# A change to a kernel

A Trainium2 kernel in raw Bass. Each change is traced through the code before it is run; then its result is given, and at the end why.

## The inputs

From the reference program:

~~~python
D_MODEL = 4096
BATCH = 1
SEQ = 256
DEPTH = 1
DEC_BATCH = 1
DEC_SEQ = 32
PAST_LEN = 512
CHUNK = 64
QBLK = 128
HD = 128
H_A = D_MODEL // (2 * HD)
KV_A = 2
H_IDX = 16
D_IDX = 64
TOPK_MAX = 256
H_B = D_MODEL // (4 * HD)
D_A = H_A * HD
D_B = H_B * 2 * HD
D_MIX = D_A + D_B
COL_SIZES = (H_A * HD, KV_A * HD, KV_A * HD, D_A, H_IDX * D_IDX, D_IDX, H_IDX,
             H_B * 2 * HD, H_B * 2 * HD, H_B * 2 * HD, D_B)
SPLIT_POINTS = tuple(int(v) for v in np.cumsum(COL_SIZES)[:-1])
N_COLS = int(sum(COL_SIZES))
ALPHA = (2.0 * DEPTH) ** 0.25
BETA = (8.0 * DEPTH) ** -0.25
LN_EPS = 1e-5
kernel_name = 'hybrid_dsa_diffattn_stream_encoder_step'
F32 = jnp.float32
_drawn_inputs = setup_inputs
def setup_inputs(seed: int = 0) -> dict:
    key = jax.random.key(seed)
    ks = jax.random.split(key, 20)
    nrm = jax.random.normal
    return {
        'x_prompt': nrm(ks[0], (BATCH, SEQ, D_MODEL), F32),
        'x_sample': nrm(ks[1], (DEC_BATCH, DEC_SEQ, D_MODEL), F32),
        'cache_a_k': nrm(ks[2], (DEPTH, DEC_BATCH, PAST_LEN, KV_A, HD), F32),
        'cache_a_v': nrm(ks[3], (DEPTH, DEC_BATCH, PAST_LEN, KV_A, HD), F32),
        'cache_a_kidx': nrm(ks[4], (DEPTH, DEC_BATCH, PAST_LEN, D_IDX), F32),
        'cache_b_k': nrm(ks[5], (DEPTH, DEC_BATCH, PAST_LEN, H_B, 2, HD), F32),
        'cache_b_v': nrm(ks[6], (DEPTH, DEC_BATCH, PAST_LEN, H_B, 2 * HD), F32),
        'c_prompt': nrm(ks[7], (BATCH, D_MODEL), F32),
        'c_sample': nrm(ks[8], (DEC_BATCH, D_MODEL), F32),
        'w_ada': nrm(ks[9], (DEPTH, D_MODEL, 3 * D_MODEL), F32) * D_MODEL ** -0.5,
        'b_ada': nrm(ks[10], (DEPTH, 3 * D_MODEL), F32) * 0.02,
        'w_in': nrm(ks[11], (DEPTH, D_MODEL, N_COLS), F32) * D_MODEL ** -0.5,
        'w_out': nrm(ks[12], (DEPTH, D_MIX, D_MODEL), F32) * (D_MIX ** -0.5) * BETA,
        'lam_q1': nrm(ks[13], (DEPTH, HD), F32) * 0.1,
        'lam_k1': nrm(ks[14], (DEPTH, HD), F32) * 0.1,
        'lam_q2': nrm(ks[15], (DEPTH, HD), F32) * 0.1,
        'lam_k2': nrm(ks[16], (DEPTH, HD), F32) * 0.1,
        'subln_g': 1.0 + 0.02 * nrm(ks[17], (DEPTH, 2 * HD), F32),
        'ln_g': 1.0 + 0.02 * nrm(ks[18], (DEPTH, D_MODEL), F32),
        'ln_b': 0.02 * nrm(ks[19], (DEPTH, D_MODEL), F32),
    }
def setup_inputs(seed=0):
    import zlib
    import numpy as np
    out = dict(_drawn_inputs(seed))
    spreads = {}
    factors = {'lam_q1': 64.0,
     'lam_k1': 64.0,
     'lam_q2': 5.695,
     'lam_k2': 6.214,
     'subln_g': 32.439,
     'ln_g': 7.835,
     'ln_b': 7.842,
     'cache_a_k': 3.077,
     'cache_a_v': 2.764}
    for name, (base, spread) in spreads.items():
        noise = np.random.default_rng([zlib.crc32(name.encode()), seed]).standard_normal(out[name].shape)
        drawn = base * np.exp(spread * noise) if base else spread * noise
        out[name] = __import__('jax').numpy.asarray(drawn.astype(out[name].dtype))
    for name, factor in factors.items():
        out[name] = (out[name] * factor).astype(out[name].dtype)
    return out
~~~

## The kernel

This version passes the check below. Parts that the changes do not touch are left out, as marked.

~~~python
from contextlib import ExitStack
import concourse.bass as bass
from concourse import mybir
F32 = mybir.dt.float32
F32R = mybir.dt.float32r
ALU = mybir.AluOpType
ACT = mybir.ActivationFunctionType
AX = mybir.AxisListType
P = 128
D = 4096
KC = D // P
NP, NSMP, PAST = 256, 32, 512
T = NP + NSMP
# ... lines 14 to 18 left out
H_A, H_B, H_IDX, D_IDX = 16, 8, 16, 64
# ... lines 20 to 26 left out
C_QA, C_KA, C_VA, C_GA = 0, 2048, 2304, 2560
C_QI, C_KI, C_WI = 4608, 5632, 5696
C_QB, C_KB, C_VB, C_GB = 5712, 7760, 9808, 11856
TW = 1024
# ... lines 31 to 37 stand in the diff
G_OUT = G_GATE + 2 * D // 512
G_END = G_OUT + D // 256
CH_A, CH_B, CH_OUT = 4, 7, 4
UA = H_A // 2
def build(nc, x_prompt, x_sample, cache_a_k, cache_a_v, cache_a_kidx, cache_b_k, cache_b_v, c_prompt,
# ... lines 43 to 45 left out
    with ctx:
        def sb(name, shape, dt=F32):
            return ctx.enter_context(nc.sbuf_tensor(name, shape, dt))
        def sem(name):
            return ctx.enter_context(nc.semaphore(name))
        WS = sb("WS", [P, 4 * TW])
        WH = sb("WH", [P, 4 * TW], F32R)
        WL = sb("WL", [P, 4 * TW], F32R)
        XH = sb("XH", [P, KC, T], F32R)
        XL = sb("XL", [P, KC, T], F32R)
        O = sb("O", [P, KC, T])
        ATT = sb("ATT", [P, 12 * TW])
        ident = sb("ident", [P, P])
        modT = sb("modT", [P, 3 * KC, 2])
# ... lines 60 to 63 left out
        small = sb("small", [P, 64])
        o = [0]
        def att(n):
            o[0] += n
# ... lines 68 to 93 stand in the diff
        WN = sb("WN", [P, 3, H_IDX])
# ... lines 95 to 101 left out
        R01 = ATT[:, 0:8 * TW].rearrange("p (t c) -> p t c", t=2)
# ... lines 103 to 109 stand in the diff
        CN = sb("CN", [P, 3, 3])
        M = [ctx.enter_context(nc.psum_tensor(f"M{i}", [P, 512], F32)) for i in range(2)]
        L = [ctx.enter_context(nc.psum_tensor(f"L{i}", [P, 512], F32)) for i in range(2)]
        S = ctx.enter_context(nc.psum_tensor("S", [P, 1024], F32))
        U = [ctx.enter_context(nc.psum_tensor(f"U{i}", [P, 512], F32)) for i in range(2)]
        full = [sem(f"tile_loaded{i}") for i in range(8)]
        hi_done, lo_done, used = sem("hi_done"), sem("lo_done"), sem("tile_used")
        main_done, main_free = sem("main_done"), sem("main_free")
        ada_free = sem("ada_free")
        mini_done, mod_done = sem("mod_transposed"), sem("mod_done")
# ... lines 120 to 122 left out
        h_done, split_hi, split_lo = sem("h_done"), sem("split_hi"), sem("split_lo")
# ... lines 124 to 129 left out
        lg_done, mx_done, ex_done, pr_done = sem("logits"), sem("maxima"), sem("exps"), sem("probs")
        tr_done, pt_done, at_done = sem("probs_transposed"), sem("probsT_out"), sem("diffT_out")
        pv_done, sq_done, rn_done, on_done = sem("pv"), sem("squares"), sem("rms"), sem("o_normed")
        ot_done, ov_done = sem("o_transposed"), sem("o_stored")
        natk_done, natk_out, natv_done, natv_out = sem("natk"), sem("natk_out"), sem("natv"), sem("natv_out")
        gx_done, gh_done, gm_done = sem("gate_copied"), sem("gate_tanh"), sem("gated")
        yt_out, yn_done, r_done = sem("yT_out"), sem("y_transposed"), sem("residual_added")
# ... lines 137 to 147 stand in the diff
            else:
# ... lines 149 to 158 stand in the diff
                sp.dma_start(WS[:, s * TW:(s + 1) * TW].rearrange("p (k c) -> p k c", k=KT)[:, :, 0:width],
                             src).then_inc(full[s], 16)
            def load_idx(t):
                src = w_in[0].rearrange("(k p) n -> p k n", p=P)[:, t * KT:(t + 1) * KT]
# ... lines 163 to 165 left out
            def group(g, load):
                for t in range(GT):
                    sp.wait_ge(lo_done, tile0(g) + t + LEAD + 1)
                    load(t)
                    yield t
            def run(steps, inserts={}):
# ... lines 172 to 179 stand in the diff
            sp.dma_start(SST[0:2, :], subln_g.rearrange("b (k p) -> (b k) p", p=P)).then_inc(const_in, 16)
            for j, v in enumerate((lam_q1, lam_k1, lam_q2, lam_k2)):
                sp.dma_start(LAMV[:, j, :], v[0].partition_broadcast(P)
# ... lines 183 to 212 stand in the diff
                kd = cache_a_kidx[0, 0].rearrange("(b p) d -> p b d", p=P)
                sp.dma_start(KIC[:, :, 0:D_IDX], kd).then_inc(kidx_in, 16)
                sp.dma_start(KIC[:, :, D_IDX:P], kd).then_inc(kidx_in, 16)
                sp.wait_ge(mini_done, ADA_G)
# ... lines 217 to 220 left out
            def store_rows(src, dst_p, dst_s, col, done, ready, n):
                sp.wait_ge(ready, n)
                sp.dma_start(dst_p.rearrange("(t p) c -> p t c", p=P)[:, :, bass.ds(col, 256)],
                             src[:, 0:TT, :]).then_inc(done, 16)
                sp.dma_start(dst_s[:, bass.ds(col, 256)], src[0:NSMP, 2 if src is KO else 6, :]).then_inc(done, 16)
# ... lines 226 to 243 left out
            def load_kc(h, col):
                src = cache_b_k[0, 0].rearrange("(b p) h m d -> p b (h m d)", p=P)
                sp.dma_start(KCb[:, :, :], src[:, :, bass.ds(col, 256)]).then_inc(kc_in, 16)
            def load_vc(h, col):
                sp.wait_ge(pv_done, UA + h)
# ... lines 249 to 284 stand in the diff
                dst = y_p[0][j * P:(j + 1) * P, :] if j < 2 else y_s[0]
# ... lines 286 to 293 left out
        def _(gp):
            n = [0]
            def link(ins):
                n[0] += 1
                ins.then_inc(pch, 1)
                gp.wait_ge(pch, n[0])
# ... lines 300 to 308 left out
            link(gp.memset(CN[:, 0, :], 1.0 / 256))
# ... lines 310 to 315 stand in the diff
                         allow_small_or_imprecise_dtypes=True))
# ... lines 317 to 325 stand in the diff
                i.then_inc(h_done, 1)
            def rms(h, c):
                gp.wait_ge(sq_done, h + 1)
# ... lines 329 to 342 left out
        def _(ac):
# ... lines 344 to 349 left out
            def ada_tile(g, t):
                n = g * KC + t
                ac.wait_ge(full[t % 8], 16 * (g * (KC // 8) + t // 8 + 1))
                if not (isinstance(g, int) and n < 4):
                    ac.wait_ge(used, n - 3)
                to_hi(n, t % 8, t % 4)
# ... lines 356 to 381 left out
            def ada_rows(g):
                ac.wait_ge(used, (g + 1) * KC)
                if not isinstance(g, int) or g > 0:
                    ac.wait_ge(mini_done, g)
                ac.activation(MROW[0:4, 0:512], M[0][0:4, :], ACT.Copy)
                ac.activation(MROW[0:4, 512:1024], M[1][0:4, :], ACT.Copy).then_inc(ada_free, 1)
            XSTEP = {**{2 + b: (0, b) for b in range(8)}, **{14 + b: (1, b) for b in range(8)},
                     **{24 + b: (2, b) for b in range(8)}}
            for t in range(KC):
                if t + LEAD < KC:
                    ada_tile(0, t + LEAD)
                else:
                    ada_tile(1, t + LEAD - KC)
# ... lines 395 to 407 stand in the diff
                else:
                    idx_tile(t + LEAD - KC)
            ada_rows(ADA_G - 1)
            def split_x(k, base):
                ac.activation(XH[:, k, :], O[:, k, :], ACT.Copy).then_inc(split_hi, 1)
# ... lines 413 to 419 left out
            def run(steps, inserts={}):
                for t in steps:
                    if t in inserts:
                        inserts[t]()
# ... lines 424 to 435 left out
            def idx_heads(j, hh):
                m = 4 * j + hh
                ac.wait_ge(rel_done, m + 1)
                if not (isinstance(j, int) and m == 0):
# ... lines 440 to 452 stand in the diff
                ac.wait_ge(idx_done, 1)
                ac.activation(KWN[:, 0:2, :], U[0][:, 0:160].rearrange("p (t c) -> p t c", t=2), ACT.Copy)
                ac.activation(KWN[0:NSMP, 2, :], U[0][0:NSMP, 160:240], ACT.Copy).then_inc(idx_out, 1)
# ... lines 456 to 482 left out
            def pt_out(u, n):
# ... lines 484 to 486 left out
                ac.activation(PTS[:, 0:4, :], S[:, 0:256].rearrange("p (b q) -> p b q", b=4), ACT.Copy)
# ... lines 488 to 498 stand in the diff
                ac.activation(ON[:, 1, :], U[0][:, 256:512], ACT.Copy, scale=RN[:, 1:2])
                ac.activation(ON[0:32, 2, :], U[1][0:32, 0:256], ACT.Copy, scale=RN[0:32, 2:3]).then_inc(on_done, 1)
# ... lines 501 to 525 left out
            def gate_in(g):
# ... lines 527 to 532 stand in the diff
                ac.wait_ge(main_free, 2 * g + 2)
                ac.activation(GH[:, :, :], GX[:, :, :], ACT.Tanh, scale=0.5).then_inc(gh_done, 1)
# ... lines 535 to 559 left out
        def _(ve):
# ... lines 561 to 568 left out
            def link(ins):
                k_[0] += 1
                ins.then_inc(vch, 1)
                ve.wait_ge(vch, base[0] + k_[0])
# ... lines 573 to 610 left out
            link(ve.memset(DB[0:64, P + 192:P + 256], FAR))
# ... lines 612 to 621 stand in the diff
                    to_lo(n, (t + LEAD) % 8, (t + LEAD) % 4)
# ... lines 623 to 632 stand in the diff
                    to_lo(n, (t + LEAD) % 8, (t + LEAD) % 4)
# ... lines 634 to 640 stand in the diff
            def group(g, last=False, first=False):
                for t in range(GT):
                    s = (t + LEAD) % 4
                    if t + LEAD < GT or not last:
                        to_lo(tile0(g) + t + LEAD, s, s, 144 if first and t + LEAD < GT else 256)
                    yield t
            def run(steps, inserts={}):
                for t in steps:
                    if t in inserts:
                        inserts[t]()
# ... lines 651 to 695 left out
            def at_out(h):
                ve.wait_ge(pt_done, UA + h + 1)
                ve.tensor_tensor(ATS[:, 0:4, :], PTS[:, 0:4, 0:32], PTS[:, 0:4, 32:64], ALU.subtract)
                ve.tensor_tensor(ATS[0:32, 4, :], PTS[0:32, 4, 0:32], PTS[0:32, 4, 32:64], ALU.subtract).then_inc(at_done, 1)
            def oa_out(u):
                ve.wait_ge(pv_done, u + 1)
                ve.tensor_scalar(O[:, bass.ds(2 * u, 2), 0:NP], U[0][:, :].rearrange("p (a b) -> p a b", a=2), 1.0, None, ALU.mult)
                ve.tensor_scalar(O[:, bass.ds(2 * u, 2), NP:T], U[1][:, 0:64].rearrange("p (a b) -> p a b", a=2), 1.0,
                                 None, ALU.mult).then_inc(ov_done, 1)
            def ob_out(h):
                ve.wait_ge(ot_done, h + 1)
                for c in range(2):
# ... lines 708 to 720 stand in the diff
                link(ve.tensor_scalar(WN[0:NSMP, 2, :], KWN[0:NSMP, 2, 64:80], H_IDX ** -0.5, None, ALU.mult))
# ... lines 722 to 760 left out
            def head(g, h, attn, proj):
                u = UA + h - 1
# ... lines 763 to 772 stand in the diff
                link(ve.scalar_tensor_tensor(GX, GH, 1.0, GX, ALU.add, ALU.mult))
                oc = O[:, bass.ds(2 * j, 2), :]
                ve.scalar_tensor_tensor(oc, GX, 0.5, oc, ALU.mult, ALU.mult).then_inc(gm_done, 1)
# ... lines 776 to 784 left out
            ve.wait_ge(ov_done, UA + H_B - 1)
            head(G_GATE, H_B, "B", False)
# ... lines 787 to 799 stand in the diff
                        ve.wait_ge(yn_done, 2 * k)
# ... lines 801 to 804 left out
            def residual(k):
                for c in range(2):
# ... lines 807 to 810 left out
                    ins = ve.scalar_tensor_tensor(R2[0:32, cols], R2[0:32, cols], ALPHA, U[c][0:32, 256:384], ALU.mult, ALU.add)
# ... lines 812 to 814 left out
                for t in range(3):
                    rows = P if t < 2 else NSMP
                    src = R01[:, t] if t < 2 else R2
                    ins = ve.bn_stats(STA[0:rows, t, bass.ds(k, 1), :].rearrange("p a b -> p (a b)"), src[0:rows, bass.ds(k * 256, 256)])
                mark(ins)
# ... lines 820 to 842 stand in the diff
                rows = P if t < 2 else NSMP
                i = ve.bn_aggr(MV[0:rows, 2 * t:2 * t + 2], STA[0:rows, t, :, :].rearrange("p a b -> p (a b)"))
            i.then_inc(mx_done, 1)
# ... lines 846 to 859 left out
        def _(pe):
# ... lines 861 to 930 left out
            def group(g, **kw):
                for t in range(GT):
                    tile(g, t, **kw)
                    yield t
            def run(steps, inserts={}):
                for t in steps:
                    if t in inserts:
                        inserts[t]()
# ... lines 939 to 993 left out
            def logits_b(h):
# ... lines 995 to 1000 stand in the diff
                    pe.matmul(L[m][:, P:3 * P], QT[:, m, P:NP], k[:, 0:NP], start=True, stop=True).then_inc(lg_done, 1)
# ... lines 1002 to 1038 left out
            def o_turn(h):
                pe.wait_ge(on_done, h + 1)
                for c in range(2):
                    for j in range(2):
# ... lines 1043 to 1048 stand in the diff
            run(group(1), {0: idx_nat, 2: idx_cache, 4: lambda: kc_turn(cka_in, 16, 0)})
# ... lines 1050 to 1070 left out
            def head(g, h, attn, proj):
# ... lines 1072 to 1077 left out
                run(group(g + 1), {
# ... lines 1079 to 1081 left out
                    4: (lambda: (pe.wait_ge(natk_out, h + 2) if proj else None, pv_b(h - 1))) if b else
# ... lines 1083 to 1096 stand in the diff
                    pe.wait_ge(r_done, 2 * k)
                else:
                    pe.wait_ge(on_done, H_B)
                for c in range(2):
# ... lines 1101 to 1110 stand in the diff
          "ln_b"]
# ... lines 1112 to 1128 left out
~~~

## The check

Each version is built for the chip and then run in the instruction-level simulator with its race detector on. The run must end, and the outputs must be finite and agree with the reference within bounds. A version can fail by a data race, a semaphore race, a deadlock, NaN or inf, wrong values, a read of memory that it has not written, or a refusal by the build. The simulator fills memory that was never written with NaN and refuses most reads of bytes that still belong to an earlier tile. The race detector takes semaphore waits and drains, with what follows from them, as order. Queue order serves between TensorE's matmuls and transposes, except in the row-tile case below; on another engine it does not order a compute instruction's write after an earlier compute instruction's read, whatever the distance. It also counts as data races, when nothing orders them, two engines on one PSUM bank and 32-partition quadrant, reads included; two matmuls from different row tiles of one tiling mode into one bank and quadrant; and two Pool instructions in which different Q7 cores both read or both write the same 16 partitions, the cores being counted from each operand's start partition. A wait on an engine's compute instruction covers its earlier compute instructions. Most reads of SBUF or PSUM bytes last written under another tensor's name are refused, padding included.

## Change 1, to the kernel above

~~~diff
--- before.py
+++ after.py
@@ -31,7 +31,14 @@
 KT = 4
 GT = KC // KT
 LEAD = 4
-ADA_G = 3 * D // TW
+ADA_G = 2 * D // TW
+GCG = D // 256
+GLOAD0, GUSE0 = (5, 8, 10, 12, 14, 16, 18, 20), (7, 9, 11, 13, 15, 17, 19, 21)
+GLOAD, GUSE = (0, 3, 6, 9, 12, 14, 16, 19), (2, 5, 8, 11, 13, 15, 18, 21)
+QLOAD, QUSE = (0, 3), (2, 5)
+QUADS = 4
+SPLIT_STEPS = tuple(range(16, 32, 2))
+GN = 2 * KT
 N_ADA = ADA_G * KC
 G_IDX, G_QI, G_KA, G_VA, G_QA, G_B = 0, 1, 5, 6, 7, 15
 G_GATE = G_B + 3 * H_B
@@ -68,26 +75,29 @@
             return slice(o[0] - n, o[0])
         PRs, PSs, QTs, KTs, Vs = att(768), att(SK), att(2 * T), att(2 * KVC), att(7 * 256)
         PTs, PT1s, PTSs, ATSs, VTs = att(512), att(256), att(320), att(160), att(2 * T)
-        KOs, ONs, JKs, KCs, DAs, _, DBs = att(768), att(768), att(256), att(1024), att(928), att(512), att(928)
+        KOs, ONs, KCs, DAs, _, DBs = att(768), att(768), att(1024), att(928), att(768), att(928)
         assert o[0] <= 12 * TW
         v3 = lambda s, a: ATT[:, s].rearrange("p (a b) -> p a b", a=a)
         PR, PS, QT, KTb, V = v3(PRs, 2), ATT[:, PSs], v3(QTs, 2), v3(KTs, 2), v3(Vs, 7)
         PT, PT1, PTS, ATS, VT = ATT[:, PTs], ATT[:, PT1s], v3(PTSs, 5), v3(ATSs, 5), v3(VTs, 2)
-        KO, ON, JK, KCb = v3(KOs, 3), v3(ONs, 3), ATT[:, JKs], v3(KCs, 4)
+        KO, ON, KCb = v3(KOs, 3), v3(ONs, 3), v3(KCs, 4)
         DB, DA = ATT[:, DBs], ATT[:, DAs]
         KIC = v3(slice(KOs.start, KOs.start + 512), 4)
         KWN = v3(slice(ONs.start, ONs.start + 240), 3)
         WTI = ATT[:, ONs.start + 256:ONs.start + 256 + T]
-        GX, GH = v3(slice(DAs.start, DAs.start + 2 * T), 2), v3(slice(DAs.start + 2 * T, DAs.start + 4 * T), 2)
-        assert DAs.start + 4 * T <= DBs.start
+        GX, GH = v3(slice(KCs.start, KCs.start + 2 * T), 2), v3(slice(KOs.start, KOs.start + 2 * T), 2)
+        GW = ATT[:, DAs.start:DAs.start + TW].rearrange("p (k c) -> p k c", k=KT)
+        GA = v3(slice(DAs.start + TW, DAs.start + TW + 512), 2)
+        assert DAs.start + TW + 512 <= DBs.start and DAs.start >= 8 * TW
         WSb = ATT[:, 0:4 * TW]
         XST = ATT[:, 4 * TW:8 * TW]
         MROW = ATT[:, 8 * TW:9 * TW]
         o[0] = 9 * TW
         LAMV = v3(att(512), 4)
         CST, CT1 = v3(att(256), 2), v3(att(256), 2)
-        SCF = ATT[:, att(2 * KC)].rearrange("p (k r) -> p k r", r=2)
-        BT = ATT[:, att(6 * KC)].rearrange("p (k r) -> p k r", r=2)
+        SCF = sb("SCF", [P, KC, 2])[:, :, :]
+        BT = sb("BT", [P, 3 * KC, 2])[:, :, :]
+        ones = sb("ones", [P, 2])
         BST, SST = ATT[:, att(P)], ATT[:, att(P)]
         assert o[0] <= DBs.start
         SC = sb("SC", [P, KC, 4], F32R)
@@ -103,7 +113,7 @@
         LNB = ATT[:, 8 * TW:12 * TW]
         OF = O[:, :, :].rearrange("p a b -> p (a b)")
         R2, LNG, YT = OF[:, 0:D], OF[:, D:2 * D], OF[:, 2 * D:2 * D + 2 * T].rearrange("p (a b) -> p a b", a=2)
-        STA = sb("STA", [P, 3, 16, 6])
+        STA = OF[:, 2 * D + 2 * T:2 * D + 2 * T + 288].rearrange("p (t g s) -> p t g s", t=3, g=16)
         NM, SM, RS = small[:, 0:5], small[:, 5:10], small[:, 10:15]
         SQ, RN, TOP8 = small[:, 15:18], small[:, 18:21], small[:, 21:29]
         MV, RSTD, NMR = small[:, 32:38], small[:, 44:47], small[:, 47:50]
@@ -137,11 +147,18 @@
         r_in, r2_in, lng_in, lnb_in = sem("x_rows_in"), sem("x_sample_in"), sem("ln_g_in"), sem("ln_b_in")
         st_k, st_v, st_i, st_y = sem("k_stored"), sem("v_stored"), sem("kidx_stored"), sem("y_stored")
         rstd_done, ln_mid, ln_fin = sem("rstd"), sem("ln_normed"), sem("ln_out")
-        cprep_pe, lam_sums, nmr_done, sq_step = sem("vectors_turned"), sem("lambda_sums"), sem("mean_over_std"), sem("square_step")
+        cprep_pe, lam_sums, nmr_done = sem("vectors_turned"), sem("lambda_sums"), sem("mean_over_std")
+        gw_in, gw_used, gs_done, split_pool = sem("gate_tile_loaded"), sem("gate_tile_used"), sem("gate_summed"), sem("split_lo_pool")
         vch, pch = sem("vector_chain"), sem("pool_chain")
         block = ctx.enter_context(nc.Block())
         def tile0(g):
             return N_ADA + GT * g
+        def merge(*plans):
+            return {t: (lambda t=t: [p[t]() for p in plans if t in p]) for p in plans for t in p}
+        def in_head(i, steps, piece):
+            return {s - GT * i: (lambda j=j: piece(j)) for j, s in enumerate(steps) if s // GT == i}
+        def in_quad(i, steps, piece):
+            return {s: (lambda j=2 * i + e: piece(j)) for e, s in enumerate(steps)}
         def products_of(eng, g, c):
             if c == 0:
                 eng.wait_ge(main_done, g + 1)
@@ -149,10 +166,10 @@
                 eng.wait_ge(used, tile0(g) + GT)
         @block.sync
         def _(sp):
-            def load_ada(n, g, t):
+            def load_ada(col, t):
                 s = t % 8
                 dst = WS[:, s * TW:(s + 1) * TW] if s < 4 else WSb[:, (s - 4) * TW:(s - 3) * TW]
-                sp.dma_start(dst, w_ada[0][t * P:(t + 1) * P, bass.ds(g * TW, TW)]).then_inc(full[s], 16)
+                sp.dma_start(dst, w_ada[0][t * P:(t + 1) * P, bass.ds(col, TW)]).then_inc(full[s], 16)
             def load_w(w, t, col, width=256):
                 src = w[0].rearrange("(k p) n -> p k n", p=P)[:, t * KT:(t + 1) * KT, bass.ds(col, width)]
                 s = t % 4
@@ -172,8 +189,15 @@
                 for t in steps:
                     if t in inserts:
                         inserts[t]()
+            def load_gate(cg, j, col):
+                if isinstance(cg, int) and cg == 0 and j == 0:
+                    sp.wait_ge(mx_done, UA)
+                else:
+                    sp.wait_ge(gw_used, GN * (GT * cg + j))
+                src = w_ada[0].rearrange("(k p) n -> p k n", p=P)[:, j * KT:(j + 1) * KT, bass.ds(col, 256)]
+                sp.dma_start(GW, src).then_inc(gw_in, 16)
             for t in range(4):
-                load_ada(t, 0, t)
+                load_ada(0, t)
             sp.dma_start(CST[0:32, 0, :], c_prompt.rearrange("b (k p) -> (b k) p", p=P)).then_inc(const_in, 16)
             sp.dma_start(CST[0:32, 1, :], c_sample.rearrange("b (k p) -> (b k) p", p=P)).then_inc(const_in, 16)
             sp.dma_start(BST[0:96, :], b_ada.rearrange("b (k p) -> (b k) p", p=P)).then_inc(const_in, 16)
@@ -183,30 +207,31 @@
                              ).then_inc(const_in, 16)
             sp.dma_start(XST[:, :], x_prompt[0][0:P, :]).then_inc(x_in, 16)
             for t in range(4, 8):
-                load_ada(t, 0, t)
+                load_ada(0, t)
             for t in range(KC):
                 sp.wait_ge(lo_done, t + 1)
                 if t + 8 < KC:
-                    load_ada(t + 8, 0, t + 8)
+                    load_ada(0, t + 8)
                 else:
-                    load_ada(t + 8, 1, t + 8 - KC)
+                    load_ada(D, t + 8 - KC)
                 if t == 11 or t == 22:
                     sp.wait_ge(xt_done, 8 * (t // 11))
                     if t == 11:
                         sp.dma_start(XST[:, :], x_prompt[0][P:2 * P, :]).then_inc(x_in, 16)
                     else:
                         sp.dma_start(XST[0:NSMP, :], x_sample[0]).then_inc(x_in, 16)
-            with sp.Fori(1, ADA_G - 1) as g:
-                for t in range(KC):
-                    sp.wait_ge(lo_done, g * KC + t + 1)
-                    if t + 8 < KC:
-                        load_ada(0, g, t + 8)
-                    else:
-                        load_ada(0, g + 1, t + 8 - KC)
+            with sp.Fori(0, ADA_G // 2 - 1) as q:
+                for e, (col, nxt) in enumerate(((D + q * TW, TW + q * TW), (TW + q * TW, D + TW + q * TW))):
+                    for t in range(KC):
+                        sp.wait_ge(lo_done, (2 * q + 1 + e) * KC + t + 1)
+                        if t + 8 < KC:
+                            load_ada(col, t + 8)
+                        else:
+                            load_ada(nxt, t + 8 - KC)
             for t in range(KC):
                 sp.wait_ge(lo_done, N_ADA - KC + t + 1 + (4 if t + 8 - KC >= 4 else 0))
                 if t + 8 < KC:
-                    load_ada(0, ADA_G - 1, t + 8)
+                    load_ada(2 * D - TW, t + 8)
                 else:
                     load_idx(t + 8 - KC)
             def caches_a():
@@ -249,36 +274,52 @@
                 src = cache_b_v[0, 0].rearrange("(b p) h d -> p b (h d)", p=P)
                 sp.dma_start(V[:, 2:6, :], src[:, :, bass.ds(col, 256)]).then_inc(vc_in, 16)
             run(group(G_B - 1, lambda t: load_w(w_in, t, C_KB)))
-            def head(h, last):
-                col = h * 256 if last else sp.snap(h * 256)
-                run(group(G_B + 3 * h, lambda t: load_w(w_in, t, C_VB + h * 256)), {2: lambda: load_kc(h, col)})
-                run(group(G_B + 3 * h + 1, lambda t: load_w(w_in, t, C_QB + h * 256)),
+            def head(h):
+                static = isinstance(h, int)
+                last = static and h == H_B - 1
+                col = h * 256 if static else sp.snap(h * 256)
+                gcol = 2 * D + h * 256 if static else sp.snap(h * 256 + 2 * D)
+                plan = [in_head(i, GLOAD0 if static and h == 0 else GLOAD, lambda j: load_gate(h, j, gcol)) for i in range(3)]
+                run(group(G_B + 3 * h, lambda t: load_w(w_in, t, C_VB + h * 256)), merge({2: lambda: load_kc(h, col)}, plan[0]))
+                run(group(G_B + 3 * h + 1, lambda t: load_w(w_in, t, C_QB + h * 256)), merge(
                     {2: lambda: store_rows(KO, flat(nbk_p), flat(nbk_s), col, st_k, natk_out, h + 2),
-                     6: lambda: load_vc(h, col)})
-                run(group(G_B + 3 * h + 2, lambda t: load_w(w_in, t, C_GA if last else C_KB + 256 + h * 256)),
-                    {5: lambda: store_rows(V, flat(nbv_p), flat(nbv_s), col, st_v, natv_out, h + 2)})
-            with sp.Fori(0, H_B - 1) as h:
-                head(h, False)
-            head(H_B - 1, True)
-            with sp.Fori(0, 7) as j:
-                run(group(G_GATE + j, lambda t: load_w(w_in, t, C_GA + 256 + j * 256)))
-            with sp.Fori(0, 8) as j:
-                run(group(G_GATE + 7 + j, lambda t: load_w(w_in, t, C_GB + j * 256)))
-            run(group(G_OUT - 1, lambda t: load_w(w_out, t, 0)))
+                     6: lambda: load_vc(h, col)}, plan[1]))
+                run(group(G_B + 3 * h + 2, lambda t: load_w(w_in, t, C_GA if last else C_KB + 256 + h * 256)), merge(
+                    {5: lambda: store_rows(V, flat(nbv_p), flat(nbv_s), col, st_v, natv_out, h + 2)}, plan[2]))
+            head(0)
+            with sp.Fori(1, H_B - 1) as h:
+                head(h)
+            head(H_B - 1)
+            nexts = [(w_in, C_GA + 256 * j) for j in range(1, 8)] + [(w_in, C_GB + 256 * j) for j in range(8)] + [(w_out, 0)]
+            for j, (w, c) in enumerate(nexts):
+                cg = H_B + j // 4
+                run(group(G_GATE + j, lambda t: load_w(w, t, c)),
+                    in_quad(j % 4, QLOAD, lambda i: load_gate(cg, i, 2 * D + 256 * cg)))
             def rows_in():
                 sp.wait_ge(gm_done, G_OUT - G_GATE)
                 sp.wait_ge(ov_done, UA + H_B)
                 sp.wait_ge(st_v, 32 * (H_B + 1))
                 sp.wait_ge(st_k, 32 * (H_B + 1))
                 sp.dma_start(R01, x_prompt[0].rearrange("(t p) c -> p t c", p=P)).then_inc(r_in, 16)
-                sp.dma_start(LNB, ln_b[0].partition_broadcast(P)).then_inc(lnb_in, 16)
             def rows2_in():
                 sp.wait_ge(split_lo, 2 * KC)
                 sp.dma_start(R2[0:NSMP, :], x_sample[0]).then_inc(r2_in, 16)
                 sp.dma_start(LNG, ln_g[0].partition_broadcast(P)).then_inc(lng_in, 16)
-            run(group(G_OUT, lambda t: load_w(w_out, t, 256)), {1: rows_in, 7: rows2_in})
-            with sp.Fori(1, G_END - G_OUT - 1) as k:
-                run(group(G_OUT + k, lambda t: load_w(w_out, t, 256 + k * 256)))
+            def out_quad(q, i0=0, i1=4, plans=({}, {}, {}, {})):
+                cg = H_B + QUADS + q
+                gcol = 2 * D + 256 * cg if isinstance(q, int) else sp.snap(2 * D + 256 * cg)
+                for i in range(i0, i1):
+                    k = 4 * q + i
+                    run(group(G_OUT + k, lambda t: load_w(w_out, t, 256 + k * 256)),
+                        merge(in_quad(i, QLOAD, lambda j: load_gate(cg, j, gcol)), plans[i]))
+            out_quad(0, plans=({1: rows_in, 7: rows2_in}, {}, {}, {}))
+            with sp.Fori(1, QUADS - 1) as q:
+                out_quad(q)
+            out_quad(QUADS - 1, 0, 3)
+            for e in range(2):
+                load_gate(GCG - 1, 6 + e, 3 * D - 256)
+            sp.wait_ge(gs_done, GCG)
+            sp.dma_start(LNB, ln_b[0].partition_broadcast(P)).then_inc(lnb_in, 16)
             for j in range(3):
                 rows = P if j < 2 else NSMP
                 src = R01[:, j, :] if j < 2 else R2
@@ -310,6 +351,7 @@
             link(gp.memset(CN[:, 1, :], EPS))
             link(gp.memset(CN[:, 2, :], -0.5))
             link(gp.memset(lamc[:, :], 1.0))
+            link(gp.memset(ones[:, :], 1.0))
             link(gp.iota(DB[:, 0:P], [[-1, P]], base=0, channel_multiplier=1, allow_small_or_imprecise_dtypes=True))
             link(gp.iota(DB[:, P:P + NP], [[-1, NP]], base=P, channel_multiplier=1, allow_small_or_imprecise_dtypes=True))
             link(gp.iota(DB[0:32, 384:928], [[-1, SK]], base=PAST, channel_multiplier=1,
@@ -317,9 +359,10 @@
             link(gp.iota(DB[32:64, 384:928], [[-1, SK]], base=PAST, channel_multiplier=1,
                          allow_small_or_imprecise_dtypes=True))
             gp.memset(small[:, 56:57], 0.0).then_inc(consts, 1)
-            gp.wait_ge(mod_done, 8)
             gp.wait_ge(xt_out, 24)
             for k in range(KC):
+                if k % 8 == 0:
+                    gp.wait_ge(mod_done, k // 4 + 2)
                 for r, (a, b) in enumerate(((0, NP), (NP, T))):
                     i = gp.tensor_scalar(O[:, k, a:b], O[:, k, a:b], modT[:, KC + k, r:r + 1], modT[:, k, r:r + 1],
                                          ALU.mult, ALU.add)
@@ -395,13 +438,21 @@
                 if t in XSTEP:
                     x_batch(*XSTEP[t])
             ada_rows(0)
-            with ac.Fori(1, ADA_G - 1) as g:
-                for t in range(KC):
-                    if t + LEAD < KC:
-                        ada_tile(g, t + LEAD)
-                    else:
-                        ada_tile(g + 1, t + LEAD - KC)
-                ada_rows(g)
+            with ac.Fori(0, ADA_G // 2 - 1) as q:
+                for e in range(2):
+                    g = 2 * q + 1 + e
+                    for t in range(KC):
+                        if t + LEAD < KC:
+                            ada_tile(g, t + LEAD)
+                        else:
+                            ada_tile(g + 1, t + LEAD - KC)
+                        if e and t == 14:
+                            ac.wait_ge(h_done, 8 * q + 8)
+                            ac.activation(small[0:1, 57:58], small[0:1, 58:59], ACT.Copy)
+                        if e and t in SPLIT_STEPS:
+                            k = bass.ds(8 * q + SPLIT_STEPS.index(t), 1)
+                            ac.activation(XH[:, k, :], O[:, k, :], ACT.Copy).then_inc(split_hi, 1)
+                    ada_rows(g)
             for t in range(KC):
                 if t + LEAD < KC:
                     ada_tile(ADA_G - 1, t + LEAD)
@@ -440,13 +491,11 @@
                     ac.wait_ge(acc_done, m)
                 ac.activation(RT[:, 0:384], L[hh % 2][:, 0:384], ACT.Relu)
                 ac.activation(RT[0:NSMP, 384:928], S[0:NSMP, 0:SK], ACT.Relu).then_inc(relu_done, 1)
-            ac.wait_ge(h_done, KC)
-            for k in range(2 * KT):
-                split_x(k, 0)
-            g0 = group(0, first=True)
-            for t in g0:
-                for k in range((t + 2) * KT, min((t + 3) * KT, KC)):
-                    split_x(k, 0)
+            for t in group(0, first=True):
+                if t in (4, 5):
+                    ac.wait_ge(h_done, KC)
+                    for k in range((t + 2) * KT, (t + 3) * KT):
+                        split_x(k, 0)
                 if t == 6:
                     evac(0, [[(KI[:, 0:NP], 0, NP, P), (KI[:, NP + PAST:KVC], NP, T, P)], [(WTI[0:16], 0, T, 16)]])
             def idx_nat():
@@ -488,11 +537,9 @@
                 ac.activation(PTS[0:32, 4, :], S[0:32, 256:320], ACT.Copy).then_inc(pt_done, 1)
             def squares(h):
                 ac.wait_ge(pv_done, UA + h + 1)
-                ac.activation(JK, U[0][:, 0:256], ACT.Square, accum_out=SQ[:, 0:1]).then_inc(sq_step, 1)
-                ac.wait_ge(sq_step, 2 * h + 1)
-                ac.activation(JK, U[0][:, 256:512], ACT.Square, accum_out=SQ[:, 1:2]).then_inc(sq_step, 1)
-                ac.wait_ge(sq_step, 2 * h + 2)
-                ac.activation(JK[0:32], U[1][0:32, 0:256], ACT.Square, accum_out=SQ[0:32, 2:3]).then_inc(sq_done, 1)
+                ac.activation(ON[:, 0, :], U[0][:, 0:256], ACT.Square, accum_out=SQ[:, 0:1])
+                ac.activation(ON[:, 1, :], U[0][:, 256:512], ACT.Square, accum_out=SQ[:, 1:2])
+                ac.activation(ON[0:32, 2, :], U[1][0:32, 0:256], ACT.Square, accum_out=SQ[0:32, 2:3]).then_inc(sq_done, 1)
             def o_norm(h):
                 ac.wait_ge(rn_done, h + 1)
                 ac.activation(ON[:, 0, :], U[0][:, 0:256], ACT.Copy, scale=RN[:, 0:1])
@@ -527,6 +574,8 @@
                 j = g - G_GATE
                 if not isinstance(j, int) or j > 0:
                     ac.wait_ge(gm_done, j)
+                else:
+                    ac.wait_ge(st_k, 32 * (H_B + 1))
                 for c in range(2):
                     products_of(ac, g, c)
                     ac.activation(GX[:, c, :], M[c][:, 0:T], ACT.Copy).then_inc(main_free, 1)
@@ -612,10 +661,10 @@
             settle()
             for t in range(4):
                 to_lo(t, t, t)
-            def mod_in(g):
+            def mod_in(g, k):
                 ve.wait_ge(mini_done, g + 1)
-                ve.tensor_tensor(modT[:, bass.ds(8 * g, 8), :], S[:, 0:16].rearrange("p (k r) -> p k r", r=2),
-                                 BT[:, bass.ds(8 * g, 8), :], ALU.add).then_inc(mod_done, 1)
+                ve.tensor_tensor(modT[:, bass.ds(k, 8), :], S[:, 0:16].rearrange("p (k r) -> p k r", r=2),
+                                 BT[:, bass.ds(k, 8), :], ALU.add).then_inc(mod_done, 1)
             def ada_steps(g):
                 for t in range(KC):
                     n = g * KC + t + LEAD
@@ -623,10 +672,17 @@
                     yield t
             for t in ada_steps(0):
                 pass
-            with ve.Fori(1, ADA_G - 1) as g:
-                for t in ada_steps(g):
-                    if t == 2:
-                        mod_in(g - 1)
+            with ve.Fori(0, ADA_G // 2 - 1) as q:
+                for e in range(2):
+                    for t in ada_steps(2 * q + 1 + e):
+                        if t == 2:
+                            mod_in(2 * q + e, e * KC + 8 * q)
+                        if e and t in SPLIT_STEPS:
+                            i = SPLIT_STEPS.index(t)
+                            k = bass.ds(8 * q + i, 1)
+                            ve.wait_ge(split_hi, 8 * q + i + 1)
+                            ve.tensor_tensor(XL[:, k, :], O[:, k, :], XH[:, k, :].bitcast(F32), ALU.subtract
+                                             ).then_inc(split_lo, 1)
             for t in range(KC):
                 n = (ADA_G - 1) * KC + t + LEAD
                 if t + LEAD < KC:
@@ -634,7 +690,7 @@
                 else:
                     to_lo(n, (t + LEAD) % 4, (t + LEAD) % 4, 144)
                 if t == 2:
-                    mod_in(ADA_G - 2)
+                    mod_in(ADA_G - 2, KC - 8)
             def split_x(k, base_):
                 ve.wait_ge(split_hi, base_ + k + 1)
                 ve.tensor_tensor(XL[:, k, :], O[:, k, :], XH[:, k, :].bitcast(F32), ALU.subtract).then_inc(split_lo, 1)
@@ -708,13 +764,31 @@
                     i = ve.tensor_scalar(O[:, bass.ds(H_A + 2 * h + c, 1), :], L[c][:, 0:T].rearrange("p (a b) -> p a b", a=1),
                                          GS[:, c:c + 1], None, ALU.mult)
                 i.then_inc(ov_done, 1)
-            for k in range(2 * KT):
-                split_x(k, 0)
+            def gate_sum(cg, j):
+                m = GT * cg + j
+                ve.wait_ge(gw_in, 16 * m + 16)
+                if j == 0 and not (isinstance(cg, int) and cg == 0):
+                    ve.wait_ge(gs_done, cg)
+                for k in range(KT):
+                    for r in range(2):
+                        w, x, a = GW[:, k, :], SCF[:, KT * j + k, r:r + 1], GA[:, r, :]
+                        if j == 0 and k == 0:
+                            i = ve.tensor_scalar(a, w, x, None, ALU.mult)
+                        else:
+                            ve.wait_ge(gw_used, GN * m + 2 * k + r - 1)
+                            i = ve.scalar_tensor_tensor(a, w, x, a, ALU.mult, ALU.add)
+                        i.then_inc(gw_used, 1)
+            def gate_mod(cg):
+                ve.wait_ge(gs_done, cg + 1)
+                ve.tensor_tensor(modT[:, bass.ds(2 * KC + 2 * cg, 2), :],
+                                 S[:, 960:968].rearrange("p (c r x) -> p c r x", c=2, r=2)[:, :, :, 0],
+                                 BT[:, bass.ds(2 * KC + 2 * cg, 2), :], ALU.add).then_inc(mod_done, 1)
             for t in group(0, first=True):
-                for k in range((t + 2) * KT, min((t + 3) * KT, KC)):
-                    split_x(k, 0)
+                if t in (4, 5):
+                    for k in range((t + 2) * KT, (t + 3) * KT):
+                        split_x(k, 0)
                 if t == 2:
-                    mod_in(ADA_G - 1)
+                    mod_in(ADA_G - 1, 2 * KC - 8)
             def wn():
                 ve.wait_ge(idx_out, 1)
                 ve.tensor_scalar(WN[:, 0:2, :], KWN[:, 0:2, 64:80], H_IDX ** -0.5, None, ALU.mult)
@@ -763,10 +837,15 @@
                 b = attn == "B"
                 sl = (slopeB, slopeB) if b else (slopeA, slopeAS)
                 gi = (lambda g: (lambda: None)) if proj else (lambda g: (lambda: gate(g)))
-                run(group(g), {3: lambda: s1(u, *sl), 6: lambda: s2(u, b), 7: gi(g)})
-                run(group(g + 1), {3: (lambda: at_out(h - 1)) if b else (lambda: None),
-                                   5: (lambda: None) if b else (lambda: oa_out(u)), 7: gi(g + 1)})
-                run(group(g + 2), {1: (lambda: ob_out(h - 1)) if b else (lambda: None), 7: gi(g + 2)})
+                if proj:
+                    plan = [in_head(i, GUSE if b else GUSE0, lambda j: gate_sum(h, j)) for i in range(3)]
+                    plan[2] = merge(plan[2], {7: lambda: gate_mod(h)})
+                else:
+                    plan = [in_quad(i, QUSE, lambda j: gate_sum(H_B, j)) for i in range(3)]
+                run(group(g), merge({3: lambda: s1(u, *sl), 6: lambda: s2(u, b), 7: gi(g)}, plan[0]))
+                run(group(g + 1), merge({3: (lambda: at_out(h - 1)) if b else (lambda: None),
+                                         5: (lambda: None) if b else (lambda: oa_out(u)), 7: gi(g + 1)}, plan[1]))
+                run(group(g + 2), merge({1: (lambda: ob_out(h - 1)) if b else (lambda: None), 7: gi(g + 2)}, plan[2]))
             def gate(g):
                 j = g - G_GATE
                 ve.wait_ge(gh_done, j + 1)
@@ -787,13 +866,23 @@
             ve.wait_ge(ov_done, UA + H_B)
             settle()
             b0 = base[0]
-            with ve.Fori(3, G_OUT - G_GATE) as j:
-                base[0] = b0 + (j - 3) * 1
-                run(group(G_GATE + j), {7: lambda: gate(G_GATE + j)})
-                assert k_[0] == 1
+            def gates_quad(q, i0=0):
+                cg = H_B + q
+                for i in range(i0, 4):
+                    j = 4 * q + i
+                    run(group(G_GATE + j), merge(in_quad(i, QUSE, lambda t: gate_sum(cg, t)),
+                                                 {6: lambda: gate_mod(cg)} if i == 3 else {},
+                                                 {7: lambda: gate(G_GATE + j)}))
+            gates_quad(0, 3)
+            with ve.Fori(1, QUADS) as q:
+                base[0] = b0 + (q - 1) * 4 + 1
                 k_[0] = 0
+                gates_quad(q)
+                assert k_[0] == 4
+            k_[0] = 0
             base[0] = b0 + G_OUT - G_GATE - 3
             def y_out(k):
+                ve.wait_ge(mod_done, ADA_G + k + 1)
                 for c in range(2):
                     products_of(ve, G_OUT + k, c)
                     if c == 0 and not (isinstance(k, int) and k == 0):
@@ -820,23 +909,32 @@
             ve.wait_ge(gm_done, G_OUT - G_GATE)
             for k in range(2 * KT):
                 split_x(k, KC)
+            plan = in_quad(0, QUSE, lambda j: gate_sum(H_B + QUADS, j))
             for t in group(G_OUT):
                 for k in range((t + 2) * KT, min((t + 3) * KT, KC)):
                     split_x(k, KC)
+                if t in plan:
+                    plan[t]()
                 if t == 6:
                     ve.wait_ge(split_lo, 2 * KC)
                     y_out(0)
             ve.wait_ge(r_in, 16)
             ve.wait_ge(r2_in, 16)
             b0 = base[0]
-            with ve.Fori(1, G_END - G_OUT - 1) as k:
-                base[0] = b0 + (k - 1) * CH_OUT
-                run(group(G_OUT + k), {3: lambda: residual(k - 1), 6: lambda: y_out(k)})
-                assert k_[0] == CH_OUT
-                k_[0] = 0
-            base[0] = b0 + CH_OUT * (G_END - G_OUT - 2)
+            def out_quad(q, i0=0):
+                cg = H_B + QUADS + q
+                for i in range(i0, 4):
+                    k = 4 * q + i
+                    base[0], k_[0] = b0 + (k - 1) * CH_OUT, 0
+                    run(group(G_OUT + k, last=isinstance(k, int) and k == G_END - G_OUT - 1), merge(
+                        in_quad(i, QUSE, lambda j: gate_sum(cg, j)), {3: lambda: residual(k - 1)},
+                        {6: lambda: gate_mod(cg)} if i == 3 else {}, {6: lambda: y_out(k)}))
+                    assert k_[0] == CH_OUT
+            out_quad(0, 1)
+            with ve.Fori(1, QUADS - 1) as q:
+                out_quad(q)
+            out_quad(QUADS - 1)
             kl = G_END - G_OUT - 1
-            run(group(G_END - 1, last=True), {3: lambda: residual(kl - 1), 6: lambda: y_out(kl)})
             residual(kl)
             ve.wait_ge(vch, base[0] + k_[0])
             for t in range(3):
@@ -995,6 +1093,7 @@
                 pe.wait_ge(main_free, 2 * (G_B + 3 * h + 2) + 2)
                 pe.wait_ge(kt_out, h + 2)
                 pe.wait_ge(ov_done, UA + h)
+                pe.wait_ge(mod_done, ADA_G + h + 1)
                 for m in range(2):
                     k = KTb[:, m, :]
                     pe.matmul(L[m][:, 0:P], QT[:, m, 0:P], k[:, 0:P], start=True, stop=True)
@@ -1043,6 +1142,14 @@
                         pe.transpose(L[c][:, j * P:(j + 1) * P], ON[:, j, c * P:(c + 1) * P], ident[:, :])
                     i = pe.transpose(L[c][:, NP:T], ON[0:32, 2, c * P:(c + 1) * P], ident[0:32, 0:32])
                 i.then_inc(ot_done, 1)
+            def gate_turn(cg):
+                pe.wait_ge(gw_used, GN * GT * (cg + 1))
+                pe.wait_ge(mod_done, ADA_G + cg)
+                for c in range(2):
+                    for r in range(2):
+                        a = 960 + 2 * (2 * c + r)
+                        i = pe.matmul(S[:, a:a + 2], GA[:, r, c * P:(c + 1) * P], ones[:, :], start=True, stop=True)
+                i.then_inc(gs_done, 1)
             for t in group(0, split=0, idx=True):
                 if t == 1:
                     mini(ADA_G - 1)
@@ -1083,14 +1190,19 @@
                        (lambda: (pe.wait_ge(natk_out, 2), pv_a(u, 1)))})
                 run(group(g + 2), {
                     **({0: lambda: o_turn(h - 1)} if b else {}),
+                    **({6: lambda: gate_turn(h)} if proj else {}),
                     **({2: lambda: nat(VT, slice(NP, T), natv_done, 1,
                                        free_k(g + 1, (on_done, h) if b else (ov_done, UA)))} if proj else {})})
             head(G_B, 0, "A", True)
             with pe.Fori(1, H_B) as h:
                 head(G_B + 3 * h, h, "B", True)
             head(G_GATE, H_B, "B", False)
-            with pe.Fori(3, G_OUT - G_GATE) as j:
-                run(group(G_GATE + j))
+            def gates_quad(q, i0=0):
+                for i in range(i0, 4):
+                    run(group(G_GATE + 4 * q + i), {6: lambda: gate_turn(H_B + q)} if i == 3 else {})
+            gates_quad(0, 3)
+            with pe.Fori(1, QUADS) as q:
+                gates_quad(q)
             def y_turn(k):
                 pe.wait_ge(main_free, 2 * (G_OUT + k) + 2)
                 if not isinstance(k, int) or k > 0:
@@ -1101,10 +1213,15 @@
                     for j in range(2):
                         pe.transpose(U[c][:, j * P:(j + 1) * P], YT[:, c, j * P:(j + 1) * P], ident[:, :])
                     pe.transpose(U[c][0:32, 256:384], YT[:, c, NP:T], ident[:, :]).then_inc(yn_done, 1)
+            def out_quad(q, i0=0):
+                for i in range(i0, 4):
+                    k = 4 * q + i
+                    run(group(G_OUT + k), {1: lambda: y_turn(k - 1),
+                                           **({6: lambda: gate_turn(H_B + QUADS + q)} if i == 3 else {})})
             run(group(G_OUT, split=KC))
-            run(group(G_OUT + 1), {1: lambda: y_turn(0)})
-            with pe.Fori(2, G_END - G_OUT) as k:
-                run(group(G_OUT + k), {1: lambda: y_turn(k - 1)})
+            out_quad(0, 1)
+            with pe.Fori(1, QUADS) as q:
+                out_quad(q)
             y_turn(G_END - G_OUT - 1)
 INPUTS = ["x_prompt", "x_sample", "cache_a_k", "cache_a_v", "cache_a_kidx", "cache_b_k", "cache_b_v", "c_prompt",
           "c_sample", "w_ada", "b_ada", "w_in", "w_out", "lam_q1", "lam_k1", "lam_q2", "lam_k2", "subln_g", "ln_g",
~~~

### Trace

1. The hunks in order.
   - Constants: ADA_G 12 to 8, plus gate schedules.
   - ATT layout: JK goes, GX/GH move to KC/KO, GW/GA sit in DA and the spare, and SCF, BT, `ones` become tensors.
   - STA moves into O.
   - Semaphores: `sq_step` out, `gw_in`, `gw_used`, `gs_done`, `split_pool` in.
   - SP: ada column order, gate loads, late LNB.
   - Pool: `ones`, staged `mod_done`.
   - ACT: early splits, a dummy copy, unchained squares, an `st_k` wait.
   - VE: `mod_in(g, k)`, `gate_sum`, `gate_mod`, quads.
   - PE: `gate_turn` into S[:, 960:968], one more wait in `logits_b`.

2. Space. With SK=544 and KVC=800, ATT adds 768+544+576+1600+1792+512+256+320+160+576+768+768+1024 = 9664 = DAs.start, which is at least 8192. Then 928+768+928 reaches 12288 = 12*TW. GW is 9664..10688 and GA 10688..11200, below DBs.start 11360. Setup ends at 9216+512+512+256 = 10496. STA takes OF 8768..9056 of 9216. SBUF gains 256+768+8 bytes and loses 1152. All fits.

3. Ada order. SP: g=0 column 0, then D; q=0 gives D and TW; q=2 gives D+2TW and 3TW, next D+3TW; the last is `2 * D - TW`. VE: `mod_in(2 * q + e, e * KC + 8 * q)` gives g=0 to 0, g=1 to 32, g=4 to 16, g=5 to 48; then g=6 to 24 and g=7 to 56. Each chunk matches its column. Pool waits k=0:2, 8:4, 16:6, 24:8, so shift and scale are both present.

4. Early splits. Could ACT's `h_done, 8 * q + 8` at e=1, t=14 block the mods it needs? Pool needs `mod_done` 2q+2, which VE issues at e=1, t=2 after PE's earlier mini. ACT runs only LEAD tiles ahead, so nothing there depends on its step 14. Chunks 0..23 are split in the loop; group 0 takes 24..27 at t=4 and 28..31 at t=5. `h_done` 32 needs `mod_in(7)`, at VE t=2. No cycle appears.

5. The dummy `ac.activation(small[0:1, 57:58], small[0:1, 58:59], ACT.Copy)`. Who writes column 58? The printed lines write 56 and several named ranges, not 58; the ACT preamble and other users of `small` are left out. This stays open and cannot be called a fault on the printed text. Column 57 feeds no printed reader.

6. Gate tile handshake. Tile m=8*cg+j loads after `gw_used` 8m, the end of tile m-1's eight instructions; VE waits `gw_in` 16m+16. Only one load is in flight, so sixteen increments cannot mix. Instruction n=2k+r waits 8m+n-1, the completion of n-2, the last writer of that GA row. At j=1, n=0 that is 8m-1, also right. First writes at j=0 wait `gs_done` cg, so PE has read GA.

7. First GW load against DA's readers. SP waits `mx_done` UA=8; u=7 is handled by VE's s1 in step 3 of G_B, and the load is at step 5. The body of s1 is left out; a maximum taken after the bias read gives the order. LAMV and CST below it are long consumed.

8. Does the load schedule lock? Steady loads 0,3,6,9,12,14,16,19 against uses 2,5,8,11,13,15,18,21: each load follows the previous use, each use follows its load. SP step t needs only VE's `to_lo` of step t, which precedes that step's insert. Load 14 sits at step 6 after `load_vc`, which needs `pv_done` UA+h from PE step 4; VE blocks only at step 7, after `at_out` at 3. For h=0, load 14 is also at step 6 and `oa_out` comes at 5, before use 15. The last use is at 21, `gate_turn` at 22 and `gate_mod` at 23. In quads the order is 0/2, 3/5, then PE 6 and VE 6. Each wait looks backwards.

9. PSUM bank of S[:, 960:968]. It is S's second bank, shared with sample logits in columns 512..543. Can `gate_turn(h)` meet a VE read of those? PE waits `gw_used` 64(h+1); that VE instruction follows s1 of the head, and a wait covers earlier instructions. ACT's printed attention copies use 0..319, the first bank. Can the next logits meet `gate_mod`? `logits_b` now waits `mod_done` ADA_G+h+1, exactly `gate_mod(h)`. Consecutive turns wait ADA_G+cg. The Trainium skill's PSUM page says a `first_mm` matmul clears bits over the bank, not data; these groups are single matmuls, so no open sum is broken by what is printed.

10. Values. lhsT = GA[:, r, c*128..], rhs = `ones`, giving [128, 2] per (c, r); column 960+2(2c+r) matches the `(c r x)` view with x=0. modT chunk 2KC+2cg+c is right. `y_out(k)` waits ADA_G+k+1; for k=15, merge runs `gate_mod(15)` before `y_out`. `ones` is linked by Pool ahead of `consts`.

11. GX over KC, GH over KO. `products_of` waits `main_done`, which covers PE's earlier reads of KCb. `st_k` 32*9 = 288 covers the KO stores, and GH follows on ACT. R01 overlays GH only after `gm_done` 16. LNB overlays GX, GW, GA and DB; it waits `gs_done` 16, behind all VE sums and PE reads of GA.

12. Squares without `sq_step`. The outputs are now three ON rows and three SQ columns, disjoint; only the last signals, and a wait on it covers the others. The WAR with `o_turn(h-1)`: PE issues it at g+2 step 0, before the `pv_b(h)` that ACT awaits. `o_norm` then waits `rn_done`, behind `sq_done`.

13. STA over O chunks 30 and 31. `residual(0)` follows `split_lo` 2*KC, after ACT's and VE's reads. Same tensor name, so no foreign bytes.

14. Chain counts. `gates_quad(0, 3)` makes one link; the loop base is b0+1+4(q-1), the end b0+13, equal to 16-3. In out_quad, k=15 ends at base b0+56 with k_=4, what `residual(kl)` expects. SP covers output groups 0..3, 4..11, 12..14, then gate tiles 6 and 7 by hand.

15. Weighing. No printed line yields a certain failure. The riskiest new access is PE's write to S's second bank beside VE, closed by `pe.wait_ge(mod_done, ADA_G + h + 1)` and the `gw_used` wait. The remaining doubt is column 58 of `small`, whose writer is not printed. The forecast is a pass.

Verdict before the run: it passes the check (chance of passing: 69 in 100).

### Result

The version passed the check.

## Why change 1 passed

A near version deadlocked:

~~~text
DeadlockException: Deadlock detected!
simulate(): machine quiescent with 25 timeline(s) still parked — deadlock:
  core 0 I-2082: parked on SemWait { wait: SyncWait { sync_type: semaphore, id: 115, ant_name: Some("mod_done"), wait_mode: sem_ge_imm, wait_value: Some(8), wait_reg: None }, receive_overhead_ns: 8 }
  core 0 I-2635: parked on SemWait { wait: SyncWait { sync_type: semaphore, id: 125, ant_name: Some("h_done"), wait_mode: sem_ge_imm, wait_value: Some(32), wait_reg: None }, receive_overhead_ns: 8 }
[cut]
~~~

From that version to this one (the hunks that bear on the fault; 7 others are left out):

~~~diff
--- before.py
+++ after.py
@@ -358,7 +360,8 @@
                          allow_small_or_imprecise_dtypes=True))
             gp.memset(small[:, 56:57], 0.0).then_inc(consts, 1)
-            gp.wait_ge(mod_done, 8)
             gp.wait_ge(xt_out, 24)
             for k in range(KC):
+                if k % 8 == 0:
+                    gp.wait_ge(mod_done, k // 4 + 2)
                 for r, (a, b) in enumerate(((0, NP), (NP, T))):
                     i = gp.tensor_scalar(O[:, k, a:b], O[:, k, a:b], modT[:, KC + k, r:r + 1], modT[:, k, r:r + 1],
@@ -436,11 +439,19 @@
                     x_batch(*XSTEP[t])
             ada_rows(0)
-            with ac.Fori(1, ADA_G - 1) as g:
-                for t in range(KC):
-                    if t + LEAD < KC:
-                        ada_tile(g, t + LEAD)
-                    else:
-                        ada_tile(g + 1, t + LEAD - KC)
-                ada_rows(g)
+            with ac.Fori(0, ADA_G // 2 - 1) as q:
+                for e in range(2):
+                    g = 2 * q + 1 + e
+                    for t in range(KC):
+                        if t + LEAD < KC:
+                            ada_tile(g, t + LEAD)
+                        else:
+                            ada_tile(g + 1, t + LEAD - KC)
+                        if e and t == 14:
+                            ac.wait_ge(h_done, 8 * q + 8)
+                            ac.activation(small[0:1, 57:58], small[0:1, 58:59], ACT.Copy)
+                        if e and t in SPLIT_STEPS:
+                            k = bass.ds(8 * q + SPLIT_STEPS.index(t), 1)
+                            ac.activation(XH[:, k, :], O[:, k, :], ACT.Copy).then_inc(split_hi, 1)
+                    ada_rows(g)
             for t in range(KC):
                 if t + LEAD < KC:
@@ -481,11 +492,9 @@
                 ac.activation(RT[:, 0:384], L[hh % 2][:, 0:384], ACT.Relu)
                 ac.activation(RT[0:NSMP, 384:928], S[0:NSMP, 0:SK], ACT.Relu).then_inc(relu_done, 1)
-            ac.wait_ge(h_done, KC)
-            for k in range(2 * KT):
-                split_x(k, 0)
-            g0 = group(0, first=True)
-            for t in g0:
-                for k in range((t + 2) * KT, min((t + 3) * KT, KC)):
-                    split_x(k, 0)
+            for t in group(0, first=True):
+                if t in (4, 5):
+                    ac.wait_ge(h_done, KC)
+                    for k in range((t + 2) * KT, (t + 3) * KT):
+                        split_x(k, 0)
                 if t == 6:
                     evac(0, [[(KI[:, 0:NP], 0, NP, P), (KI[:, NP + PAST:KVC], NP, T, P)], [(WTI[0:16], 0, T, 16)]])
@@ -664,8 +673,15 @@
             for t in ada_steps(0):
                 pass
-            with ve.Fori(1, ADA_G - 1) as g:
-                for t in ada_steps(g):
-                    if t == 2:
-                        mod_in(g - 1)
+            with ve.Fori(0, ADA_G // 2 - 1) as q:
+                for e in range(2):
+                    for t in ada_steps(2 * q + 1 + e):
+                        if t == 2:
+                            mod_in(2 * q + e, e * KC + 8 * q)
+                        if e and t in SPLIT_STEPS:
+                            i = SPLIT_STEPS.index(t)
+                            k = bass.ds(8 * q + i, 1)
+                            ve.wait_ge(split_hi, 8 * q + i + 1)
+                            ve.tensor_tensor(XL[:, k, :], O[:, k, :], XH[:, k, :].bitcast(F32), ALU.subtract
+                                             ).then_inc(split_lo, 1)
             for t in range(KC):
                 n = (ADA_G - 1) * KC + t + LEAD
@@ -768,11 +784,10 @@
                                  S[:, 960:968].rearrange("p (c r x) -> p c r x", c=2, r=2)[:, :, :, 0],
                                  BT[:, bass.ds(2 * KC + 2 * cg, 2), :], ALU.add).then_inc(mod_done, 1)
-            for k in range(2 * KT):
-                split_x(k, 0)
             for t in group(0, first=True):
-                for k in range((t + 2) * KT, min((t + 3) * KT, KC)):
-                    split_x(k, 0)
+                if t in (4, 5):
+                    for k in range((t + 2) * KT, (t + 3) * KT):
+                        split_x(k, 0)
                 if t == 2:
-                    mod_in(ADA_G - 1)
+                    mod_in(ADA_G - 1, 2 * KC - 8)
             def wn():
                 ve.wait_ge(idx_out, 1)
~~~

The place most likely to break is the end of the ada phase. With ADA_G at 8, the eighth `mod_done` comes from `mod_in(ADA_G - 1, ...)`, which VE runs at t == 2 of group 0. With 12 it came from the loop.

In the near version Pool stood at `gp.wait_ge(mod_done, 8)` before any modulation. ACT stood at `ac.wait_ge(h_done, KC)` ahead of group 0. VE ran `split_x(k, 0)` ahead of group 0, waiting on `split_hi` that only ACT raises. VE could not reach t == 2, so the eighth increment never came. I-2082 (`mod_done` 8) is likely Pool and I-2635 (`h_done` 32) likely ACT; the message names no engine, and the VE wait is cut.

Here VE has no split ahead of `mod_in` that depends on the eighth. Pool takes chunks as `mod_done` reaches 2, 4, 6, 8. Chunks 0 to 23 are split in three loop trips behind `h_done` 8, 16, 24. Chunks 24 to 31 wait until t 4 and 5, after VE's t == 2. PE's `mini(ADA_G - 1)` at t == 1 needs `ada_rows(ADA_G - 1)`, which ACT issues before group 0. The rule is plain program order per engine, from the code.

On a chip. No chip run of this version is shown, and a pass in the simulator leaves that open.

The trace in hindsight. The forecast was right. Step 4 decided it: `h_done` 32 needs `mod_in(7)` at VE t = 2, and the last eight chunks wait for t 4 and 5. Step 4 did not remark that the drop from 12 to 8 turns the eighth `mod_done` into the last one of the ada phase (`gate_mod` raises it again later), which, with the splits ahead of it, locked the near version. Steps 5 and 7 rested on left-out lines: the writer of column 58 of `small`, and the body of s1. The result settles both for the checker only: no unwritten read and no race on DA were reported.

To carry over. When a loop that raises a semaphore is shortened, find which instruction now supplies each fixed wait count on it, and whether that supplier sits behind work that needs the waiter.
